# A change to a kernel

A Trainium2 kernel in raw Bass. Each change is traced through the code before it is run; then its result is given, and at the end why.

## The inputs

From the reference program:

~~~python
D_MODEL = 1024
BATCH = 1
SEQ = 512
DEPTH = 2
N_MEM = 256
EPS = 1e-6
HEAD_DIM = 128
RET_HEADS = D_MODEL // (2 * HEAD_DIM)
RET_DK = HEAD_DIM
RET_DV = HEAD_DIM
RET_CHUNK = 128
ROPE_BASE = 10000.0
HG_HEADS = D_MODEL // (2 * HEAD_DIM)
HG_DK = HEAD_DIM
HG_DV = HEAD_DIM
HG_CHUNK = 64
F_FLOOR = 1e-6
DSA_HEADS = D_MODEL // HEAD_DIM
DSA_HD = HEAD_DIM
DSA_BRANCHES = ((128, 1), (512, 4), (2048, 16))
DSA_BLOCK = 128
REL_BUCKETS = 32
REL_MAX_DIST = 2048
XA_HEADS = 4
XA_HD = D_MODEL // XA_HEADS
D_FF = ((8 * D_MODEL // 3 + 127) // 128) * 128
CONV_W = 3
N_EVEN = (DEPTH + 1) // 2
N_ODD = DEPTH // 2
EV_SIZES = (RET_HEADS * RET_DK, RET_HEADS * RET_DK, RET_HEADS * RET_DV, RET_HEADS * RET_DV,
            HG_HEADS * HG_DK, HG_HEADS * HG_DK, HG_HEADS * HG_DV, HG_HEADS * HG_DV)
EV_IN = sum(EV_SIZES)
EV_OUT = RET_HEADS * RET_DV + HG_HEADS * HG_DV
OD_IN = 3 * DSA_HEADS * DSA_HD
OD_OUT = DSA_HEADS * DSA_HD
HEAD_DIM_2 = 64
D_ATTN = D_MODEL // 2
def setup_inputs(seed=0):
    out = dict(first_inputs(seed))
    for name, value in second_inputs(seed + 1).items():
        if name != "x":
            out[name + "_2"] = value
    return out
def setup_inputs(seed=0):
    import zlib
    import numpy as np
    out = dict(_drawn_inputs(seed))
    spreads = {}
    factors = {'ev_ret_norm_g': 3.48,
     'ev_hg_norm_g': 3.3,
     'od_q_norm_g': 8.0,
     'od_k_norm_g': 8.0,
     'xa_norm_g': 8.0,
     'xa_mem_norm_g': 6.813,
     'xa_q_norm_g': 8.0,
     'xa_k_norm_g': 8.0,
     'ffn_conv_b': 4.454,
     'q_norm_g_2': 21.444,
     'k_norm_g_2': 8.0,
     'norm_ffn_g_2': 3.242,
     'pool_scale_2': 3.101}
    for name, (base, spread) in spreads.items():
        noise = np.random.default_rng([zlib.crc32(name.encode()), seed]).standard_normal(out[name].shape)
        drawn = base * np.exp(spread * noise) if base else spread * noise
        out[name] = jnp.asarray(drawn.astype(out[name].dtype))
    for name, factor in factors.items():
        out[name] = (out[name] * factor).astype(out[name].dtype)
    return out
~~~

## The kernel

This version passes the check below. Parts that the changes do not touch are left out, as marked.

~~~python
import contextlib
import math
import numpy as np
import concourse.bass as bass
from concourse import mybir
F32 = mybir.dt.float32
F32R = mybir.dt.float32r
I32 = mybir.dt.int32
ALU = mybir.AluOpType
ACT = mybir.ActivationFunctionType
AX = mybir.AxisListType
P = 128
S = 512
M = 256
D = 1024
KT = D // P
ST = S // P
FT = 22
EPS = 1e-6
# ... lines 20 to 42 left out
LAG = 3
# ... lines 44 to 89 left out
        self.base, self.off = 0, 0
# ... lines 91 to 101 left out
        self.eng, self.sem = eng, chain_sem
        self.job = Pos()
        self.unit = Pos()
        self.piece = Pos()
        self.ar = Pos()
        self.sq = Pos()
        self.stat = Pos()
        self.bc = Pos()
# ... lines 110 to 112 left out
        self.row = Pos()
# ... lines 114 to 117 left out
        self.pv = Pos()
# ... lines 119 to 129 left out
        before = {k: (pos.base, pos.off) for k, pos in self.all.items()}
# ... lines 131 to 135 left out
        for k, (base, off) in before.items():
# ... lines 137 to 140 left out
def program(nc, a, out, scratch):
    ctx = contextlib.ExitStack()
    with ctx:
        WS_T = 44
        base = (nc.sbuf_base + 31) // 32 * 32
        ws = ctx.enter_context(nc.sbuf_tensor("ws", [P, WS_T, S], F32))
        assert nc.sbuf_base - base == WS_T * S * 4
        wsr = nc.alloc_sbuf_tensor_at("wsr", [P, WS_T, S], F32R, offset=base)
        def sb(name, shape, dt=F32):
            return ctx.enter_context(nc.sbuf_tensor(name, shape, dt))
        def sem(name):
            return ctx.enter_context(nc.semaphore(name))
# ... lines 153 to 158 left out
        sq = sb("sq", [P, 2, 2, S])
# ... lines 160 to 174 left out
        fbc = sb("fbc", [8, 1])
        halves = sb("halves", [P, 2])
        neghalf = sb("neghalf", [P, 1])
        ms = sb("ms", [P, 32])
        rsq = sb("rsq", [P, 32])
        rsb = sb("rsb", [P, 32])
        gqk = sb("gqk", [P, 6])
        lbt = sb("lbt", [P, 24])
# ... lines 183 to 189 stand in the diff
        G = ctx.enter_context(nc.psum_tensor("G", [P, 4, S], F32))
        psS = ctx.enter_context(nc.psum_tensor("psS", [P, 2, S], F32))
        psT = ctx.enter_context(nc.psum_tensor("psT", [P, 2, S], F32))
        st = psS[:, 0, 0:64]
# ... lines 194 to 197 left out
        KX, MV, XQ, XP, XPT = 12, 16, 20, 28, 32
        MEMT, MH, ML = (0, 24), (4, 28), (8, 32)
        XOL, XOH = 0, 36
        OQ, OK, OV, OE, OP, OPT = 0, 8, 16, 24, 32, 36
        FQ, FK, FV, FP, CDEC, FNC, FPT, CX, CB, CC, PX_, PINV, PL = 0, 4, 8, 12, 42, 16, 24, 32, 34, 36, 38, 40, 42
        MG, GATE, MGH, MGL = 8, 16, 24, 32
# ... lines 204 to 211 left out
        at = 0
# ... lines 213 to 217 left out
        memt = [flat(at, 4).rearrange("p (k c) -> p k c", c=M) for at in MEMT]
        kx = flat(KX, 4).rearrange("p (k c) -> p k c", c=M)
# ... lines 220 to 234 left out
        job_done, job_free, piece_done = sem("job_done"), sem("job_free"), sem("piece_done")
        act_read = sem("act_read")
        sq_ready, sq_used = sem("sq_ready"), sem("sq_used")
        ms_ready, rs_ready = sem("ms_ready"), sem("rs_ready")
        cols_ready, rb_ready = sem("cols_ready"), sem("rb_ready")
# ... lines 240 to 242 left out
        s_done, mx_ready, p_exp, p_ready = sem("s_done"), sem("mx_ready"), sem("p_exp"), sem("p_ready")
        t_done, pt_ready = sem("t_done"), sem("pt_ready")
        x_in = [sem("x_in0"), sem("x_in1"), sem("x_in2"), sem("x_in3")]
        par_in, table_in = sem("par_in"), sem("table_in")
        mem_in, e_in, pinv_in = sem("mem_in"), sem("e_in"), sem("pinv_in")
        consts = sem("consts")
# ... lines 249 to 255 stand in the diff
        rs_done, rp_ready = sem("rs_done"), sem("rp_ready")
        mean_done, xc_ready = sem("mean_done"), sem("xc_ready")
        fw_in, fw_ready, f_act, c_ready = sem("fw_in"), sem("fw_ready"), sem("f_act"), sem("c_ready")
# ... lines 259 to 261 left out
        ln_in, ln_ready, scan_ready = sem("ln_in"), sem("ln_ready"), sem("scan_ready")
# ... lines 263 to 332 left out
        def _(pe):
# ... lines 334 to 374 left out
            def stats(kind, m, ntt=ST, npairs=4, st=st, added=None):
                if m == 0:
                    wait(pe, ms_ready, c.stat.v)
                if added is None:
                    pe.wait_ge(sq_ready, c.sq.v + 1)
                else:
                    pe.wait_ge(pair_ready, added)
                for tt in range(ntt):
                    for t in range(2 if added is None else 1):
                        lhs = sq[:, c.sq.p, t, tt * P:tt * P + P]
                        if kind == "all":
                            mm = pe.matmul(st[:, tt:tt + 1], lhs, ones[:, 0:1],
                                           start=(m == 0 and t == 0 and tt == 0),
                                           stop=(m == npairs - 1 and t == 1), skip_group_check=True)
                        elif kind == "pair":
                            col = m * ntt + tt
                            mm = pe.matmul(st[:, col:col + 1], lhs, ones[:, 0:1], start=(t == 0),
                                           stop=(t == 1 or added is not None))
                        elif kind == "tile":
                            col = (2 * m + t) * ntt + tt
                            mm = pe.matmul(st[:, col:col + 1], lhs, ones[:, 0:1], start=True, stop=True)
                        else:
                            col = ((2 * m + t) * ntt + tt) * 2
                            mm = pe.matmul(st[:, col:col + 2], lhs, halves[:, 0:2], start=True, stop=True)
                mm.then_inc(sq_used, 1)
                c.sq.off += 1
                if m == npairs - 1:
                    c.stat.off += 1
# ... lines 403 to 447 left out
            def first_jobs(spread_out=True, halves_in=False):
                def first(k):
# ... lines 450 to 457 left out
                if halves_in:
                    pe.wait_ge(w0_ready, 1)
                    take_job()
                    end_job(two_tiles(h_op, range(KT), operand=first))
                    c.unit.off += 1
                else:
# ... lines 464 to 476 stand in the diff
                        wait(pe, pt_ready, c.row.v + (r - 1))
                        for kt in range(nk(r)):
                            mm = pe.transpose(psT[:, r % 2, kt * P:kt * P + P], probs(r)[:, kt * P:kt * P + P],
                                              ident[:])
                        mm.then_inc(t_done, 1)
# ... lines 482 to 487 stand in the diff
                        if r % (ST * per_job) == ST * per_job - 1:
                            end_job(mm)
                c.row.off += rows
                c.lay.off += 1
            h_op, a_op = (hH, hL), (aH, aL)
            m_ops = [(mH[l], mL[l]) for l in range(2)]
            od_op = (wsr[:, OQ:OQ + KT, :], wsr[:, OK:OK + KT, :])
# ... lines 495 to 517 left out
            def bias_rows(part):
                if part == 0:
                    pe.wait_ge(b33_in, 32)
                    pe.wait_ge(b33_mask, 1)
                    pe.wait_ge(ms_ready, c.stat.v)
# ... lines 523 to 530 left out
            for l in range(2):
# ... lines 532 to 648 left out
                else:
# ... lines 650 to 703 left out
                    def score(r):
# ... lines 705 to 709 left out
                    for s_ in range(32 + PV_LAG):
                        if s_ < 32:
                            wait(pe, mx_ready, c.row.v + (s_ - 1))
                            score(s_).then_inc(s_done, 1)
# ... lines 714 to 723 left out
                        if r >= 0:
                            h, qt = r // ST, r % ST
                            pe.wait_ge(pt_ready, c.row.v + (r + 1))
                            if qt == 0:
                                pe.wait_ge(job_free, values + 2 + 2 * (h // 2))
                                if h > 1:
                                    pe.wait_ge(pv_free, c.pv.v + h - 1)
# ... lines 731 to 741 left out
                for j in range(8):
                    if j < 4:
                        plain(m_ops[l], w=M)
                    else:
                        token_major(m_ops[l], ntt=2)
                    if j == 0:
                        total()
                    if j == 1:
# ... lines 750 to 762 stand in the diff
                        mm = pe.matmul(psS[:, r % 2, 0:M], ws[:, XQ + 2 * h + t, qt * P:qt * P + P],
                                       kx[:, 2 * h + t, :], start=(t == 0), stop=(t == 1))
                    return mm
                def pv(h, qt):
                    for t in range(2):
                        for kt in range(2):
                            mm = pe.matmul(G[:, c.job.p * 2 + t, qt * P:qt * P + P],
# ... lines 770 to 776 stand in the diff
                first_jobs()
                stats("half", 0, npairs=1)
                pe.wait_ge(fw_ready, c.lay.v - 2)
                take_job()
                for k in range(KT):
                    for n, (w, h) in enumerate(((fH, hH), (fH, hL), (fL, hH))):
                        mm = pe.matmul(G[:, c.job.p * 2, :], w[:, k * 8:k * 8 + P], h[:, k, :],
# ... lines 784 to 933 left out
        def _(act):
            c = Counts(act, act_chain)
            activation = nc.scalar.activation
            def split(done=job_done, count=None):
                g = c.unit
                act.wait_ge(raw_in[g.p], (g.base + (g.off - g.p)) * 8 + 16)
                if count is not None:
                    act.wait_ge(done, count)
                activation(wH[:, g.p, :], raw[:, g.p, :], ACT.Copy).then_inc(wh_ready, 1)
                g.off += 1
            def step(read=None, unit=True):
                act.wait_ge(job_done, c.job.v + 1)
                g = G[:, c.job.p * 2:c.job.p * 2 + 2, :]
                if read:
                    read(g)
                c.job.off += 1
                if unit:
                    split(job_done, c.job.v)
            def square(src, w=S):
                wait(act, sq_used, c.sq.v - 1)
                activation(sq[:, c.sq.p, :, 0:w], src, ACT.Square).then_inc(sq_ready, 1)
                c.sq.off += 1
            def store(dst, func):
                def read(g):
                    activation(dst, g, func).then_inc(act_read, 1)
                    c.ar.off += 1
                return read
# ... lines 961 to 963 left out
                    activation(oH[k], src(k) if src else tn[:, k % 2, 0:w], ACT.Copy).then_inc(nh_ready, 1)
                    c.nrm.off += 1
# ... lines 966 to 972 stand in the diff
                for jj in range(4):
                    if pieces:
                        for n in range(2):
                            act.wait_ge(piece_done, c.piece.v + 1)
                            c.piece.off += 1
                            split(piece_done, c.piece.v)
# ... lines 979 to 988 left out
            def attention(rows, nk, probs, exp, copy, out_h, per_job, between=None):
                n_out = 0
                def out():
                    nonlocal n_out
                    step(store(out_h(n_out), ACT.Copy), unit=False)
                    n_out += 1
                for s_ in range(rows + LAG):
                    if s_ < rows:
                        act.wait_ge(mx_ready, c.row.v + (s_ + 1))
                        exp(s_).then_inc(p_exp, 1)
                    r = s_ - LAG
# ... lines 1000 to 1006 stand in the diff
                        out()
                out()
                c.row.off += rows
                c.lay.off += 1
            def exp_plain(r, p_):
                return activation(p_, p_, ACT.Exp, bias=mxt[:, r % 4:r % 4 + 1], accum_out=den[:, r % 4:r % 4 + 1])
            def copy_rows(pt, at=lambda r: (r // ST, r % ST), n=None):
# ... lines 1014 to 1019 left out
            def ffn(l, gain):
                def pair_step(i):
                    act.wait_ge(job_free, c.job.v + 3)
                    if l is not None:
                        for t in range(2):
                            ins = activation(sq[:, 0, t, :], tn[:, t, :], ACT.Identity,
                                             bias=par1[:, l, bass.ds(i * 2 + (P1["cb"][0] + t), 1)],
                                             scale=par1[:, l, bass.ds(i * 2 + (P1["cw"][0] + 2 * FT + t), 1)])
                        ins.then_inc(act_y, 1)
# ... lines 1029 to 1070 left out
            def bias_exps():
# ... lines 1072 to 1078 left out
                act.dma_start(scratch.rearrange("h (p w) -> h p w", w=E_W + 1)[:, :, 0:E_W],
                              bs.unsqueeze(1).to_broadcast([8, P, E_W])).then_inc(bias_out, 16)
# ... lines 1081 to 1083 left out
            for l in range(2):
                if l == 0:
# ... lines 1086 to 1093 left out
                    act.wait_ge(ln_in, 1)
# ... lines 1095 to 1104 left out
                    for h in range(4):
                        activation(ws[:, ZA + h, :], ws[:, CUM + h, :], ACT.Exp)
                        activation(ws[:, ZB + h, :], ws[:, CUM + h, :], ACT.Exp, scale=-1.0).then_inc(he_exp, 1)
# ... lines 1108 to 1110 left out
                    for n in range(24, 32):
                        act.wait_ge(hs_done, n + 1)
                        b, h = psS[:, n % 2, :], n % 4
                        if n < 28:
                            ins = activation(hsx1[:, h], b.rearrange("p (k q) -> p k q", q=P)[:, 0:2, :], ACT.Copy)
# ... lines 1116 to 1121 stand in the diff
                    for m in range(2):
                        c.job.off += 1
                        act.wait_ge(job_free, c.job.v + 2)
                        square(ws[:, OS2 + 2 * m:OS2 + 2 * m + 2, :])
                    heads(h_tiles[4:8])
                else:
# ... lines 1128 to 1133 left out
                    probs = lambda r: ws[:, OP + r % 4, 0:(r % ST + 1) * P]
# ... lines 1135 to 1139 left out
                    def head_out(h):
                        act.wait_ge(pv_done, c.pv.v + h + 1)
                        activation(wsr[:, OQ + h, :], G[:, 1 + 2 * (h % 2), :], ACT.Copy).then_inc(pvh_ready, 1)
                    value_half(0)
                    for s_ in range(32 + LAG):
                        if s_ < 32:
                            act.wait_ge(mx_ready, c.row.v + (s_ + 1))
                            exp_plain(s_, probs(s_)).then_inc(p_exp, 1)
                        r = s_ - LAG
                        if r >= 0:
                            act.wait_ge(t_done, c.row.v + (r + 1))
# ... lines 1151 to 1156 stand in the diff
                            elif s_ == last[3] + 1:
                                value_half(1)
                        if s_ >= 9 and s_ % 4 == 1:
# ... lines 1160 to 1163 left out
                    c.pv.off += 8
                residual(mem=l, begun=l == 1)
                for j in range(8):
                    step((lambda g: square(g[:, :, 0:M], M)) if j < 4 else None)
# ... lines 1168 to 1180 stand in the diff
                act.dma_start(ws[:, PINV:PINV + 2, :], a["pool_inv"].rearrange("p (a b) -> p a b", b=S))\
                    .then_inc(pinv_in, 16)
                act.dma_start(fwr[:], a["units"][bass.ds(l * UNITS_2 + (sum(UNITS_1) + 10), 1)]
                              .rearrange("u p (k c) -> p (u k) c", c=P)[:, 0:KT, 0:8]).then_inc(fw_in, 16)
                step(square)
                step(square)
# ... lines 1187 to 1193 left out
                def half_square(t):
                    act.wait_ge(job_done, c.job.v + 1)
                    if t == 0:
                        wait(act, sq_used, c.sq.v - 1)
                        activation(sq[:, c.sq.p, 0, :], G[:, c.job.p * 2, :], ACT.Square).then_inc(act_read, 1)
                        c.ar.off += 1
                    else:
                        activation(sq[:, c.sq.p, 1, :], G[:, c.job.p * 2, :], ACT.Square).then_inc(sq_ready, 1)
# ... lines 1202 to 1221 left out
                probs = lambda r: ws[:, FP + r % 4, 0:(fox_row(r)[1] + 1) * P]
# ... lines 1223 to 1260 left out
                activation(wsr[:, CC:CC + 2, :], ws[:, CX:CX + 2, :], ACT.Copy).then_inc(cvh_ready, 1)
# ... lines 1262 to 1275 left out
        def _(dve):
            c = Counts(dve, dve_chain)
            V = nc.vector
            def split():
                g = c.unit
                dve.wait_ge(wh_ready, g.v + 1)
                V.tensor_tensor(wL[:, g.p, :], raw[:, g.p, :], wH[:, g.p, :].bitcast(F32), ALU.subtract)\
                    .then_inc(wl_ready, 1)
                g.off += 1
            def step(read=None, unit=True, act_too=False):
                dve.wait_ge(job_done, c.job.v + 1)
                if act_too:
                    dve.wait_ge(act_read, c.ar.v + 1)
                    c.ar.off += 1
                g = G[:, c.job.p * 2:c.job.p * 2 + 2, :]
                if read:
# ... lines 1292 to 1298 stand in the diff
            def store(dst, form=lambda g: g, mul=None):
                def read(g):
                    if mul is None:
                        V.tensor_copy(dst, form(g)).then_inc(job_free, 1)
                    else:
                        V.tensor_scalar(dst, form(g), mul, None, ALU.mult).then_inc(job_free, 1)
                return read
            quarters = lambda g: g.rearrange("p a (b c) -> p (a b) c", c=256)
            def squared(m, read):
                def both(g):
                    dve.wait_ge(sq_ready, c.sq.v + (m + 1))
                    read(g)
                return both
            def rstd(pairs, cols, count):
                c.sq.off += pairs
                dve.wait_ge(sq_used, c.sq.v)
                V.tensor_scalar(ms[:, 0:cols], st[:, 0:cols], 1.0 / count, EPS, ALU.mult, ALU.add).then_inc(ms_ready, 1)
                c.stat.off += 1
                dve.wait_ge(rs_ready, c.stat.v)
            def fold(m):
                a_, b_ = (c.sq.off + m) % 2, (c.sq.off + m + 1) % 2
                if m:
                    dve.wait_ge(sq_ready, c.sq.v + m + 1)
                    if m > 1:
                        dve.wait_ge(sq_used, c.sq.v + m - 1)
                    V.tensor_tensor(sq[:, a_], sq[:, a_], sq[:, b_], ALU.add).then_inc(sq_used, 1)
                if m == 3:
                    dve.wait_ge(sq_used, c.sq.v + 3)
                    V.tensor_tensor(sq[:, a_, 0, :], sq[:, a_, 0, :], sq[:, a_, 1, :], ALU.add).then_inc(sum_ready, 1)
# ... lines 1328 to 1332 left out
            def rstd_raw(pairs, dst, dup, count):
                n = 32 // (4 * dup)
                rows = lambda t: t[:, 0:32].rearrange("p (n c) -> p n c", n=n)
# ... lines 1336 to 1359 left out
                def read(g):
                    for tt in range(ST):
                        ins = V.tensor_scalar(dst[:, tt, :], quarters(g)[:, tt, :], rbc[:, tt * dup:tt * dup + 1],
                                              None, ALU.mult)
                    ins.then_inc(job_free, 1)
                return read
            def scaled(dst):
                def read(g):
                    V.tensor_tensor(dst, g, rb_pair, ALU.mult).then_inc(job_free, 1)
                return read
            def columns(first, n=ST):
                wait(dve, rb_ready, c.bc.v - 1)
                V.tensor_copy(wide[:, c.bc.p, 0:n], rsb[:, first:first + n]).then_inc(cols_ready, 1)
                c.bc.off += 1
# ... lines 1374 to 1378 left out
            def norm(src, gain, w=S, tiles=range(KT)):
                dve.wait_ge(rb_ready, c.bc.v)
# ... lines 1381 to 1386 left out
            def half_step(read, unit=False):
                dve.wait_ge(job_done, c.job.v + 1)
                read(G[:, c.job.p * 2, :]).then_inc(job_free, 1)
# ... lines 1390 to 1392 left out
            def residual(pieces=False, mem=None, gain=None, begun=False):
                for jj in range(4):
# ... lines 1395 to 1397 left out
                    def add(g):
# ... lines 1399 to 1411 left out
                    if mem is not None and jj == 0:
                        split()
                        rstd(4, 2, D)
                        columns(0, 2)
                    else:
                        fold(jj)
# ... lines 1418 to 1424 stand in the diff
                    def tail(g):
                        V.tensor_tensor(out_l(n_out), g, out_h(n_out).bitcast(F32), ALU.subtract).then_inc(job_free, 1)
                    step(tail, unit=False, act_too=True)
                    n_out += 1
                for s_ in range(rows + 2):
                    if s_ < rows:
                        dve.wait_ge(s_done, c.row.v + (s_ + 1))
                        row(s_)
                    r = s_ - 1
                    if 0 <= r < rows:
# ... lines 1435 to 1440 stand in the diff
                out()
                c.row.off += rows
                c.lay.off += 1
            def row_max(r, src):
                return V.tensor_reduce(mxt[:, r % 4:r % 4 + 1], src, AX.X, ALU.max, negate=True)
            def ffn(l, gain, before=None):
                def pair_step(i):
                    step(scaled(tn[:]), unit=False)
                    split()
                    if l is not None:
                        dve.wait_ge(act_y, c.hd.v + 1)
                        for tap, lag in ((1, 1), (0, 2)):
                            for t in range(2):
                                w = par1[:, l, bass.ds(i * 2 + (P1["cw"][0] + tap * FT + t), 1)]
                                ins = V.scalar_tensor_tensor(sq[:, 0, t, lag:S], tn[:, t, 0:S - lag], w,
# ... lines 1456 to 1458 left out
                        ins.then_inc(taps_ready, 1)
# ... lines 1460 to 1465 left out
                    split()
                rstd(4, ST, D)
# ... lines 1468 to 1474 stand in the diff
                if before:
                    before()
# ... lines 1477 to 1487 left out
            def bias_rows(part):
# ... lines 1489 to 1491 left out
                else:
# ... lines 1493 to 1498 left out
                    V.tensor_tensor(bb, bb, bm.unsqueeze(1).to_broadcast([8, 3, E_W]), ALU.subtract).then_inc(bias_sub, 1)
            m4, lb, oml = lbt[:, 12:16], lbt[:, 16:20], lbt[:, 20:24]
            def bounds():
                c.link(V.tensor_tensor(m4, colx("lb", 0, 4), colx("lb", 4, 4), ALU.max))
                c.link(V.tensor_tensor(m4, m4, colx("lb", 8, 4), ALU.max))
                V.tensor_tensor(lbt[:, 0:12].rearrange("p (r h) -> p r h", r=3),
                                colx("lb", 0, 12).rearrange("p (r h) -> p r h", r=3),
                                m4.unsqueeze(1).to_broadcast([P, 3, 4]), ALU.subtract).then_inc(lb_sub, 1)
# ... lines 1507 to 1556 left out
            for l in range(2):
                if l == 0:
                    def rotary(dst):
                        def read(g):
                            p0, p1 = slice(0, 64), slice(64, P)
                            V.tensor_tensor(dst, g, rot_c.unsqueeze(1).to_broadcast([P, 2, S]), ALU.mult)
                            V.tensor_tensor(tn[p0], g[p1], rot_s[p1].unsqueeze(1).to_broadcast([64, 2, S]), ALU.mult)
                            ins = V.tensor_tensor(tn[p1], g[p0], rot_s[p0].unsqueeze(1).to_broadcast([64, 2, S]), ALU.mult)
                            ins.then_inc(job_free, 1)
                            dve.wait_ge(job_free, c.job.v + 3)
                            c.link(V.tensor_tensor(dst, dst, tn[:], ALU.add))
                        return read
                    rb0 = tn[:, 0, :]
                    def by_rb(at):
                        def read(g):
                            V.tensor_tensor(ws[:, at:at + 2, :], g, rb0.unsqueeze(1).to_broadcast([P, 2, S]), ALU.mult)\
                                .then_inc(job_free, 1)
                        return read
                    def forget(jj):
# ... lines 1576 to 1578 left out
                        for t in range(2):
                            h = 2 * jj + t
                            ins = V.tensor_scalar(f2[:, t, :], f2[:, t, :], oml[:, h:h + 1], lb[:, h:h + 1],
# ... lines 1582 to 1585 left out
                    for j in range(12):
# ... lines 1587 to 1600 left out
                            bias_rows(j - 2)
                        if j == 2:
                            bounds()
# ... lines 1604 to 1610 stand in the diff
                        if s_ < 16:
                            h, jb = s_ // 4, s_ % 4
                            w = S - jb * P
# ... lines 1614 to 1619 left out
                    for h in range(4):
                        dve.wait_ge(mean_done, h + 1)
                        V.scalar_tensor_tensor(ws[:, XC + h, :], psS[:, h % 2, :], -1.0 / P, ws[:, OS + h, :],
                                               ALU.mult, ALU.add).then_inc(xc_ready, 1)
                    def head_norm(src, gain, gate, to=None):
                        rstd(2, 16, P)
                        first = c.bc.off
                        columns(0)
                        for h in range(4):
                            if h < 3:
                                columns(4 * h + 4)
                            dve.wait_ge(rb_ready, c.bc.v - (1 if h < 3 else 0))
# ... lines 1632 to 1639 left out
                    for h in range(4):
                        ins = V.tensor_tensor_scan(ws[:, CUM + h, :], ws[:, RST, :], ws[:, CUM + h, :], 0.0,
                                                   ALU.mult, ALU.add)
                    ins.then_inc(scan_ready, 1)
# ... lines 1644 to 1668 left out
                    for lev in range(7):
                        for h in range(4):
# ... lines 1671 to 1677 left out
                            if lev < 6:
                                b = psS[:, n % 2, :].rearrange("p (k q) -> p k q", q=P)
                                d = ws[:, DD + h, :].rearrange("p (k q) -> p k q", q=P)
                                if lev == 0:
                                    ins = V.tensor_tensor(d, b, hmask[:, 0:1, :].to_broadcast([P, 4, P]), ALU.mult)
                                else:
                                    wait(dve, hm_ready, n - 3)
                                    ins = V.copy_predicated(d, hmask[:, lev:lev + 1, :].bitcast(I32)
                                                            .to_broadcast([P, 4, P]), b)
                                ins.then_inc(hm_ready, 1)
# ... lines 1688 to 1696 left out
                else:
                    rstd(4, ST, D)
                    by_token(1)
                    for j in range(9):
                        if j < 4:
                            step(squared(j, store(ws[:, OK + 2 * j:OK + 2 * j + 2, :])))
                        elif j < 8:
                            if j == 4:
                                rstd_raw(4, rsb, 1, P)
                                first = c.bc.off
# ... lines 1707 to 1711 left out
                        if 5 <= j <= 8:
                            dve.wait_ge(rb_ready, c.bc.v)
                            for h in (2 * j - 10, 2 * j - 9):
                                ins = V.tensor_tensor(ws[:, OK + h, :], ws[:, OK + h, :], psT[:, (first + h) % 2, :], ALU.mult)
                            if j < 8:
                                for h in (2 * j - 8, 2 * j - 7):
                                    columns(4 * h)
                            else:
                                ins.then_inc(keys_ready, 1)
# ... lines 1721 to 1727 stand in the diff
                        h, qt = r // ST, r % ST
                        c.link(V.scalar_tensor_tensor(probs(r), psS[:, r % 2, 0:(qt + 1) * P], rsq[:, r:r + 1],
                                                      ws[:, OE + h, (3 - qt) * P:S], ALU.mult, ALU.add))
                        row_max(r, probs(r)).then_inc(mx_ready, 1)
                    def value_half(j, t):
                        def read(g):
                            for tt in (2 * t, 2 * t + 1):
                                ins = V.tensor_scalar(ov[:, tt, j * 256:j * 256 + 256],
                                                      g[:, (tt % 2) * 256:(tt % 2) * 256 + 256], rbc[:, tt:tt + 1],
                                                      None, ALU.mult)
                            return ins
                        half_step(read, unit=t == 1)
                    def head_out(h):
                        dve.wait_ge(pvh_ready, c.pv.v + h + 1)
# ... lines 1742 to 1744 left out
                    for s_ in range(32 + 2):
# ... lines 1746 to 1749 left out
                        if 0 <= r < 32:
                            dve.wait_ge(p_exp, c.row.v + (r + 1))
# ... lines 1752 to 1770 left out
                def add_pair(j, w):
                    dve.wait_ge(sq_ready, c.sq.v + j + 1)
                    s2 = sq[:, (c.sq.off + j) % 2]
                    V.tensor_tensor(s2[:, 0, 0:w], s2[:, 0, 0:w], s2[:, 1, 0:w], ALU.add).then_inc(pair_ready, 1)
                for j in range(8):
# ... lines 1776 to 1780 left out
                    if j < 4:
                        add_pair(j, M)
                    if 1 <= j <= 4:
                        norm(lambda k: x[:, k, :], lambda k: col1(l, "xa", k), tiles=range(2 * j - 2, 2 * j))
# ... lines 1785 to 1813 stand in the diff
                else:
                    ffn(1, lambda k: col2("mix", k), lambda: second_gains(par2[:, 0:1, :], fb[:, 0:1]))
            with c.repeat(2, chain=CHAIN_2, **LAYER) as l:
                rstd(4, ST, D)
                by_token(2)
                columns(0)
                step(squared(0, store(ws[:, FK:FK + 2, :])))
# ... lines 1821 to 1839 left out
                V.tensor_tensor_scan(ws[0:8, CDEC, :], ones[0:8, 0:1].to_broadcast([8, S]), ft(3), 0.0,
                                     ALU.mult, ALU.add).then_inc(c_ready, 1)
                rstd_part_scaled(rsq[:, 0:16])
                dve.wait_ge(rb_ready, c.bc.v)
                V.tensor_tensor(ws[:, FK, :], ws[:, FK, :], psT[:, 0, :], ALU.mult).then_inc(k0_ready, 1)
                column_pairs(8)
                step(tokens(ws[:, FV:FV + 4, 0:256], 2))
                dve.wait_ge(rb_ready, c.bc.v)
# ... lines 1848 to 1854 stand in the diff
                    n = (qt + 1) * P
                    col = ((h // 2) * 4 + qt) * 2 + h % 2
                    if r in (0, 8):
                        dve.wait_ge(c_in[r // 8], (c.lay.v - 2) * 16)
                    c.link(V.scalar_tensor_tensor(probs(r), psS[:, r % 2, 0:n], rsq[:, col:col + 1],
                                                  ws[:, FNC + h, 0:n], ALU.mult, ALU.add))
                    own = ws[:, FP + r % 4, qt * P:n]
                    c.link(V.tensor_tensor(own, own, causal[:], ALU.add))
                    row_max(r, probs(r)).then_inc(mx_ready, 1)
                def half(read, unit=False):
                    dve.wait_ge(job_done, c.job.v + 1)
                    read(G[:, c.job.p * 2, :]).then_inc(job_free, 1)
# ... lines 1867 to 1879 left out
                def half_values(t):
                    def read(g):
                        for i in range(2):
                            tt = 2 * t + i
                            ins = V.tensor_scalar(ws[:, FV + tt, 256:512], g[:, i * 256:i * 256 + 256],
                                                  rbc[:, tt * 2:tt * 2 + 1], None, ALU.mult)
                        return ins
# ... lines 1887 to 1889 left out
                def half_keys(t):
                    k_ = ws[:, FK + 2 + t, :]
                    dve.wait_ge(rb_ready, c.bc.v)
# ... lines 1893 to 1954 left out
                for jj in range(4):
                    def pools(g):
                        dve.wait_ge(act_read, c.ar.v + 1)
                        c.ar.off += 1
                        for t in range(2):
                            ins = V.scalar_tensor_tensor(ws[:, MG + 2 * jj + t, :], g[:, t, :], col2("ps", 2 * jj + t),
# ... lines 1961 to 1965 left out
                for tap, lag in ((2, 0), (1, 1), (0, 2)):
                    for t in range(2):
                        w = col2("cw", tap * 2 + t)
                        if lag == 0:
                            ins = V.tensor_scalar(y[:, t, :], z[:, t, :], w, None, ALU.mult)
                        else:
                            ins = V.scalar_tensor_tensor(y[:, t, lag:S], z[:, t, 0:S - lag], w, y[:, t, lag:S],
# ... lines 1973 to 1979 left out
                def branch(unit):
                    for jj in range(4):
                        def gated(g):
# ... lines 1983 to 1988 left out
                            ins = V.tensor_tensor(o, o, sq[:, c.mg.p], ALU.add)
                            ins.then_inc(mg_ready, 1)
# ... lines 1991 to 2000 left out
        def _(pool):
            c = Counts(pool, pool_chain)
            W = nc.gpsimd
            W.memset(ident[:], 0.0).then_inc(pool_chain, 1)
            c.chain.off += 1
            W.memset(ones[:], 1.0).then_inc(consts, 1)
            W.memset(neghalf[:], -0.5).then_inc(consts, 1)
            pool.wait_ge(pool_chain, 1)
# ... lines 2009 to 2017 stand in the diff
                for k in range(len(oH)):
                    pool.wait_ge(nh_ready, c.nrm.v + 1)
                    W.tensor_tensor(oL[k], src(k) if src else tn[:, k % 2, 0:w], oH[k].bitcast(F32), ALU.subtract).then_inc(nl_ready, 1)
# ... lines 2021 to 2033 left out
            def level_sums():
                pool.wait_ge(tn_ready, c.nrm.v + 4)
                pool.wait_ge(t4_ready, 1)
                for i, half in enumerate((8, 16, 32, 64, 128)):
                    if i:
                        pool.wait_ge(tb_ready, i)
                    pair = sums[half // 2].rearrange("p h (n two) -> p h n two", two=2)
                    W.tensor_tensor(sums[half], pair[:, :, :, 0], pair[:, :, :, 1], ALU.mult).then_inc(tb_ready, 1)
            rstd(rsb, ST)
            for l in range(2):
# ... lines 2044 to 2051 left out
                else:
                    rstd(rsb, 32)
                    rstd(rsq, 32)
# ... lines 2055 to 2061 stand in the diff
                    rstd(rsb, ST)
            c.job.off = sum(JOBS_1)
            c.lay.off = 3
            c.sq.off, c.bc.off, c.row.off, c.piece.off = 0, 0, 0, 0
            with c.repeat(2, chain=CHAIN_P, job=JOBS_2, stat=6, hd=FT // 2, lay=1, mg=8, mh=4):
                rstd(rsb, ST)
                rstd(rsb, 16)
# ... lines 2069 to 2072 left out
                pool.wait_ge(kv_ready, c.lay.v + 1)
# ... lines 2074 to 2085 left out
                W.tensor_tensor(pb[64:P], pb[64:P], u[64:P], ALU.subtract).then_inc(pd_ready, 1)
# ... lines 2087 to 2094 left out
                for jj in range(4):
                    pool.wait_ge(mgh_ready, c.mh.v + 1)
                    W.tensor_tensor(wsr[:, MGL + 2 * jj:MGL + 2 * jj + 2, :], ws[:, MG + 2 * jj:MG + 2 * jj + 2, :],
                                    wsr[:, MGH + 2 * jj:MGH + 2 * jj + 2, :].bitcast(F32), ALU.subtract).then_inc(mgl_ready, 1)
# ... lines 2099 to 2131 left out
        both = np.zeros((P, UNIT), np.float32)
# ... lines 2133 to 2167 left out
~~~

## The check

Each version is built for the chip and then run in the instruction-level simulator with its race detector on. The run must end, and the outputs must be finite and agree with the reference within bounds. A version can fail by a data race, a semaphore race, a deadlock, NaN or inf, wrong values, a read of memory that it has not written, or a refusal by the build. The simulator fills memory that was never written with NaN and refuses most reads of bytes that still belong to an earlier tile.

## Change 1, to the kernel above

~~~diff
--- before.py
+++ after.py
@@ -183,7 +183,7 @@
         mxt = sb("mxt", [P, 4])
         den = sb("den", [P, 4])
         rden = sb("rden", [P, 4])
-        tick = sb("tick", [P, 1])
+        tick = sb("tick", [P, 4])
         fwr = sb("fwr", [P, KT, 8])
         fH = sb("fH", [P, FW], F32R)
         fL = nc.alloc_sbuf_tensor_at("fL", [P, FW], F32R, offset=hmask_at + 4 * P * 4)
@@ -249,7 +249,7 @@
         dve_chain, act_chain, pool_chain = sem("dve_chain"), sem("act_chain"), sem("pool_chain")
         kv_ready, keys_ready = sem("kv_ready"), sem("keys_ready")
         out_done = sem("out_done")
-        pair_ready = sem("pair_ready")
+        pair_ready, last_ready = sem("pair_ready"), sem("last_ready")
         g_in, half_in, w0_round, w0_ready, rot_in = (sem("g_in"), sem("half_in"), sem("w0_round"), sem("w0_ready"),
                                                      sem("rot_in"))
         b_done, b_read = sem("b_done"), sem("b_read")
@@ -464,13 +464,17 @@
                     plain(h_op, operand=first)
                 c.rw.off += 8
                 plain(h_op, operand=second)
-            def attention(rows, nk, probs, score, pv, per_job, scores_read):
+            def attention(rows, nk, probs, score, pv, per_job, scores_read, l, keys_read):
                 pe.wait_ge(kv_ready, c.lay.v + 1)
-                pe.wait_ge(ms_ready, c.stat.v)
+                pe.wait_ge(ms_ready, keys_read + 2)
                 for s_ in range(rows + PV_LAG):
                     if s_ < rows:
+                        if s_ == 12:
+                            pe.wait_ge(last_ready, l + 1)
                         wait(pe, scores_read, c.row.v + (s_ - 1))
                         score(s_).then_inc(s_done, 1)
+                    if s_ == 1:
+                        stats("pair", 3, st=G[:, c.job.p * 2 + 1, :])
                     r = s_ - LAG
                     if 0 <= r < rows:
                         pe.wait_ge(p_ready, c.row.v + (r + 1))
@@ -482,6 +486,8 @@
                     r = s_ - PV_LAG
                     if r >= 0:
                         pe.wait_ge(pt_ready, c.row.v + (r + 1))
+                        if r == 0:
+                            pe.wait_ge(ms_ready, keys_read + 4)
                         if r % (ST * per_job) == 0:
                             take_job()
                         mm = pv(r // ST, r % ST)
@@ -750,13 +756,15 @@
                         spread()
                     if 1 <= j <= 4:
                         stats("pair", j - 1, ntt=2, added=7 * l + j)
+                keys_read = c.stat.v
                 for j in range(4):
                     plain(h_op, operand=normed if j == 0 else None)
                     spread(w=M)
                     if j:
-                        stats("pair", j - 1, added=7 * l + 4 + j)
+                        pe.wait_ge(ms_ready, c.stat.v)
+                        stats("pair", j - 1, npairs=j, st=st if j < 3 else G[:, c.job.p * 2, :],
+                              added=7 * l + 4 + j)
                 c.nrm.off += 8
-                stats("pair", 3)
                 def score(r):
                     h, qt = r // ST, r % ST
                     for t in range(2):
@@ -770,7 +778,7 @@
                                            xv[:, kt, h * 256 + t * P:h * 256 + t * P + P],
                                            xpt[:, h % 2, kt, qt * P:qt * P + P], start=(kt == 0), stop=(kt == 1))
                     return mm
-                attention(16, lambda r: 2, lambda r: ws[:, XP + r % 4, 0:M], score, pv, 1, p_exp)
+                attention(16, lambda r: 2, lambda r: ws[:, XP + r % 4, 0:M], score, pv, 1, p_exp, l, keys_read)
                 residual(xo_op, operand=stored(c.job.off))
                 ffn()
             with c.repeat(2, **LAYER):
@@ -966,7 +974,6 @@
             h_tiles = [hH[:, k, :] for k in range(KT)]
             def residual(pieces=False, mem=None, gain=None, begun=False):
                 if mem is not None:
-                    act.dma_start(memt[mem], a["mem"]).then_inc(mem_in, 16)
                     act.wait_ge(mem_in, 16 * (mem + 1))
                     for m in range(4):
                         square(memt[mem][:, 2 * m:2 * m + 2, :], M)
@@ -1000,7 +1007,7 @@
                     if r >= 0:
                         act.wait_ge(t_done, c.row.v + (r + 1))
                         copy(r).then_inc(pt_ready, 1)
-                    if between and s_ == rows - LAG:
+                    if between and s_ == 3:
                         between()
                     h = (s_ - PV_LAG) // ST - 1
                     if (s_ - PV_LAG) % ST == 0 and h >= 0 and h % per_job == per_job - 1:
@@ -1116,6 +1123,7 @@
                         else:
                             ins = activation(ws[:, SX2 + h, :], b, ACT.Copy)
                         ins.then_inc(hc_ready, 1)
+                    act.dma_start(memt[0], a["mem"]).then_inc(mem_in, 16)
                     step()
                     in_place(GG + 2, ACT.Silu)
                     heads(h_tiles[0:4], src=lambda k: ws[:, RO + k, :])
@@ -1151,6 +1159,8 @@
                             copy(r).then_inc(pt_ready, 1)
                         if s_ == 1:
                             value_half(1)
+                        elif s_ == 20:
+                            act.dma_start(memt[1], a["mem"]).then_inc(mem_in, 16)
                         for last in (FILL_V2, FILL_V3):
                             if s_ == last[1] + 1:
                                 value_half(0)
@@ -1168,13 +1178,15 @@
                     if 1 <= j <= 4:
                         heads(h_tiles[2 * j - 2:2 * j])
                 for j in range(4):
-                    step(square)
+                    step(square, unit=j < 3)
+                    if j == 2:
+                        activation(tick[:, 2 + l:3 + l], neghalf[:], ACT.Exp)
                 xprobs = lambda r: ws[:, XP + r % 4, 0:M]
                 def exp(r):
                     return activation(xprobs(r), psS[:, r % 2, 0:M], ACT.Exp, bias=mxt[:, r % 4:r % 4 + 1],
                                       scale=rsq[:, r:r + 1], accum_out=den[:, r % 4:r % 4 + 1])
                 attention(16, None, xprobs, exp, copy_rows(xpt, n=2),
-                          lambda m: wsr[:, XOH + 2 * m:XOH + 2 * m + 2, :], 1)
+                          lambda m: wsr[:, XOH + 2 * m:XOH + 2 * m + 2, :], 1, lambda: split(job_done, c.job.v))
                 residual(gain=lambda k: col1(l, "ffn", k))
                 ffn(l, (lambda k: col1(1, "mix", k)) if l == 0 else (lambda k: col2("mix", k)))
             with c.repeat(2, chain=2, **LAYER) as l:
@@ -1292,7 +1304,7 @@
                     read(g)
                 else:
                     dve.wait_ge(job_free, c.job.v + 2)
-                    V.memset(tick[:], 0.0).then_inc(job_free, 1)
+                    V.memset(tick[:, 0:1], 0.0).then_inc(job_free, 1)
                 c.job.off += 1
                 if unit:
                     split()
@@ -1418,7 +1430,7 @@
                         split()
                     if mem is not None and jj == 1:
                         norm(lambda k: memt[mem][:, k, :], lambda k: col1(mem, "mem", k), M)
-            def attention(rows, probs, row, out_h, out_l, per_job):
+            def attention(rows, probs, row, out_h, out_l, per_job, between):
                 n_out = 0
                 def out():
                     nonlocal n_out
@@ -1435,6 +1447,7 @@
                         dve.wait_ge(p_exp, c.row.v + (r + 1))
                         c.link(V.reciprocal(rden[:, r % 4:r % 4 + 1], den[:, r % 4:r % 4 + 1]))
                         V.tensor_scalar(probs(r), probs(r), rden[:, r % 4:r % 4 + 1], None, ALU.mult).then_inc(p_ready, 1)
+                    between(s_)
                     h = (s_ - PV_LAG) // ST - 1
                     if (s_ - PV_LAG) % ST == 0 and h >= 0 and h % per_job == per_job - 1:
                         out()
@@ -1468,7 +1481,7 @@
                 columns(0)
                 spread_rms()
                 dve.wait_ge(job_free, c.job.v + 2)
-                V.memset(tick[:], 0.0)
+                V.memset(tick[:, 0:1], 0.0)
                 per_chain = 1 if l is not None else 0
                 with c.repeat(FT // 2, job=2, unit=2, hd=1, chain=per_chain) as i:
                     pair_step(i)
@@ -1604,7 +1617,7 @@
                         elif j == 3:
                             c.link(V.tensor_copy(rb0, psT[:, 0, :]))
                             bias_sums()
-                    V.memset(tick[:], 0.0).then_inc(ln_in, 1)
+                    V.memset(tick[:, 0:1], 0.0).then_inc(ln_in, 1)
                     dve.wait_ge(table_in, 16)
                     n_out = 0
                     for s_ in range(17):
@@ -1721,7 +1734,7 @@
                                 rstd_raw(4, rsq, 1, P)
                     dve.wait_ge(keys_ready, 1)
                     dve.wait_ge(job_free, c.job.v + 2)
-                    V.memset(tick[:], 0.0).then_inc(kv_ready, 1)
+                    V.memset(tick[:, 0:1], 0.0).then_inc(kv_ready, 1)
                     dve.wait_ge(e_in, 16)
                     probs = lambda r: ws[:, OP + r % 4, 0:(r % ST + 1) * P]
                     def row(r):
@@ -1785,29 +1798,54 @@
                 rstd(4, 8, 256)
                 first = c.bc.off
                 columns(0, 2)
-                for j in range(4):
-                    if j < 3:
-                        columns(2 * j + 2, 2)
-                    def queries(g):
+                def queries(j):
+                    def read(g):
                         for t in range(2):
                             ins = V.tensor_scalar(ws[:, XQ + 2 * j + t, :], g[:, t, :],
                                                   gqk[:, 1 + 2 * l + t:2 + 2 * l + t], None, ALU.mult)
                         ins.then_inc(job_free, 1)
-                    step(squared(j, queries))
-                    if j < 3:
-                        add_pair(j, S)
-                    dve.wait_ge(rb_ready, c.bc.v - (1 if j < 3 else 0))
-                    ins = V.tensor_tensor(kx[:, 2 * j:2 * j + 2, :], kx[:, 2 * j:2 * j + 2, :],
-                                          psT[:, (first + j) % 2, 0:M].unsqueeze(1).to_broadcast([P, 2, M]), ALU.mult)
+                    return squared(j, read)
+                def key_scale(j):
+                    return V.tensor_tensor(kx[:, 2 * j:2 * j + 2, :], kx[:, 2 * j:2 * j + 2, :],
+                                           psT[:, (first + j) % 2, 0:M].unsqueeze(1).to_broadcast([P, 2, M]), ALU.mult)
+                def query_norm(j):
+                    dve.wait_ge(sq_used, c.sq.v + j + 1)
+                    at = st if j < 2 else G[:, pv_slot * 2 + j - 2, :]
+                    V.tensor_scalar(ms[:, 4 * j:4 * j + 4], at[:, 4 * j:4 * j + 4], 1.0 / 256, EPS, ALU.mult, ALU.add)\
+                        .then_inc(ms_ready, 1)
+                    c.stat.off += 1
+                norms = c.stat.v
+                pv_slot = c.job.p
+                for j in range(3):
+                    columns(2 * j + 2, 2)
+                    step(queries(j))
+                    add_pair(j, S)
+                    dve.wait_ge(rb_ready, c.bc.v - 1)
+                    ins = key_scale(j)
+                    if j:
+                        query_norm(j - 1)
                 ins.then_inc(kv_ready, 1)
-                rstd(4, 16, 256)
                 xprobs = lambda r: ws[:, XP + r % 4, 0:M]
                 def row(r):
+                    if r % 4 == 0:
+                        dve.wait_ge(rs_ready, norms + r // 4 + 1)
                     c.link(row_max(r, psS[:, r % 2, 0:M]))
                     V.tensor_tensor(mxt[:, r % 4:r % 4 + 1], mxt[:, r % 4:r % 4 + 1], rsq[:, r:r + 1], ALU.mult)\
                         .then_inc(mx_ready, 1)
+                def between(s_):
+                    if s_ == 1:
+                        query_norm(2)
+                    elif s_ == 2:
+                        step(queries(3), unit=False)
+                        dve.wait_ge(rb_ready, c.bc.v)
+                        key_scale(3).then_inc(last_ready, 1)
+                    elif s_ == 3:
+                        query_norm(3)
+                    elif s_ == 4:
+                        split()
+                        c.sq.off += 4
                 attention(16, xprobs, row, lambda m: wsr[:, XOH + 2 * m:XOH + 2 * m + 2, :],
-                          lambda m: wsr[:, XOL + 2 * m:XOL + 2 * m + 2, :], 1)
+                          lambda m: wsr[:, XOL + 2 * m:XOL + 2 * m + 2, :], 1, between)
                 residual(gain=lambda k: col1(l, "ffn", k))
                 if l == 0:
                     ffn(0, lambda k: col1(1, "mix", k))
@@ -1848,7 +1886,7 @@
                 V.tensor_tensor(ws[:, FK + 1, :], ws[:, FK + 1, :], psT[:, 1, :], ALU.mult).then_inc(keys_ready, 1)
                 dve.wait_ge(job_free, c.job.v + 2)
                 dve.wait_ge(keys_ready, c.lay.v - 1)
-                V.memset(tick[:], 0.0).then_inc(kv_ready, 1)
+                V.memset(tick[:, 0:1], 0.0).then_inc(kv_ready, 1)
                 probs = lambda r: ws[:, FP + r % 4, 0:(fox_row(r)[1] + 1) * P]
                 def row(r):
                     h, qt = fox_row(r)
@@ -2009,9 +2047,9 @@
             W.affine_select(out=ident[:], in_=ident[:], compare_op=ALU.not_equal, fill=1.0, base=0,
                             pattern=[[-1, P]], channel_multiplier=1).then_inc(consts, 1)
             pool.wait_ge(consts, 5)
-            def rstd(dst, cols):
+            def rstd(dst, cols, at=0):
                 pool.wait_ge(ms_ready, c.stat.v + 1)
-                W.tensor_tensor(dst[:, 0:cols], ms[:, 0:cols], neghalf[:].to_broadcast([P, cols]), ALU.pow)\
+                W.tensor_tensor(dst[:, at:at + cols], ms[:, at:at + cols], neghalf[:].to_broadcast([P, cols]), ALU.pow)\
                     .then_inc(rs_ready, 1)
                 c.stat.off += 1
             def tails(oH, oL, w=S, src=None):
@@ -2055,7 +2093,8 @@
                 norm(m_h[l], m_l[l], M)
                 norm()
                 rstd(rsb, 8)
-                rstd(rsq, 16)
+                for j in range(4):
+                    rstd(rsq, ST, ST * j)
                 rstd(rsb, ST)
                 ffn()
                 if l == 0:
~~~

### Trace

**Step 1. Inventory, in diff order.**
- `tick` grows from [P,1] to [P,4], 12 bytes per partition.
- New semaphore `last_ready`.
- PE `attention` gains `l, keys_read`. It waits `ms_ready, keys_read + 2` on entry, `last_ready` at s_ 12 and `ms_ready, keys_read + 4` before the first `pv`. It also runs `stats("pair", 3, ...)` at s_ 1 into a G bank.
- PE query loop: each stats call becomes its own group, with m=2 going to a G bank.
- ACT `residual` loses the `mem` DMA. That DMA moves into layer 0 (`memt[0]`) and to s_ 20 of layer 1 (`memt[1]`).
- ACT `between` moves to s_ 3 and cross attention now passes it a split. An Exp on `tick[:, 2+l]` is added.
- DVE tick memsets are narrowed to column 0.
- DVE `attention` calls `between(s_)`. The fourth query job, the fourth key scaling and norms 2 and 3 move inside it.
- Pool `rstd` takes `at`, and four small calls replace `rstd(rsq, 16)`.

**Step 2. Statistics counts.** Do PE, DVE and Pool agree on `stat`? PE calls use `npairs=j` with m=j-1 for j=1,2,3, so each adds one, and the m=3 call with npairs=4 adds the fourth. DVE runs `query_norm` four times with `c.stat.off += 1`. Pool runs `rstd(rsq, ST, ST * j)` four times. All add 4. Row r waits `norms + r // 4 + 1`, so row 0 needs one result, row 8 three and row 12 four. Columns r of `rsq` are therefore ready before use. ACT reads `rsq[:, r]` behind `mx_ready`, which row r raises after that wait.

**Step 3. Banks of the statistics.** `st` is `psS[:, 0, 0:64]`. m=0 and m=1 write columns 0-3 and 4-7 there. PE waits `ms_ready, c.stat.v` before each, so norm 0 is read before m=1 writes. Score 0 overwrites bank 0 of psS only after `keys_read + 2`, when norms 0 and 1 have been read.

For m=2 the target is G bank 2p, where p is the slot after four jobs. Four jobs over two slots return to DVE's `pv_slot`. Query jobs 0 and 2 used slot p. `pair_ready` number 7l+7 comes from `add_pair(2)`, which DVE issues after `queries(2)` and which waits on ACT's square of job 2. Both readers of slot p are finished. Columns 8-11 are written and `at[:, 8:12]` is read.

For m=3 the target is bank 2p+1, columns 12-15, also idle. The first `pv` waits `keys_read + 4`. These banks close.

**Step 4. The sq slots.** ACT's fourth square waits `sq_used` at base+2, meaning stats m=1 is done, and writes that slot. PE's m=3 call has `added` None, so it waits `sq_ready` base+4 and sums both halves. DVE keeps `c.sq.off` unchanged until s_ 4, so `squared(3, ...)` waits base+4 and `query_norm(3)` waits `sq_used` base+4. This is consistent.

**Step 5. Progress.** DVE s_ 0 needs score 0 and `rs_ready` norms+1. DVE s_ 1 raises `p_ready` 1, then norm 2 needs stats m=2, already issued before attention. At s_ 2 it needs job 3 and the fourth spread, both issued by PE before attention. At s_ 3 it needs stats m=3, issued at PE s_ 1. At s_ 4 `split()` needs ACT's split at its s_ 3, which waits on `t_done` 1 and job 3's `job_done`. PE's `last_ready` wait at s_ 12 is met from DVE s_ 2. No cycle shows.

**Step 6. kx and XQ.** Rows 0-11 read `kx` tiles 0-5 and XQ tiles 0-5, covered by `kv_ready` on the third `key_scale`. Rows 12-15 read tiles 6 and 7, covered by `last_ready`, l+1 = 1 then 2.

**Step 7. psT.** `key_scale(3)` reads `psT[:, (first + j) % 2, 0:M]`. It used to finish before `kv_ready`, so before any attention transpose. Now it runs at DVE s_ 2. Can a transpose reach that bank first?

DVE order by hand:
- s_ 1: row(1) raises mx 2, then probs 0 scaled, `p_ready` 1.
- s_ 2: row(2) raises mx 3, probs 1 scaled, `p_ready` 2, then `step(queries(3))`, then `key_scale(3)` raising `last_ready`.

PE order:
- s_ 3: score(3) behind `p_exp` 2, then transposes of r=0 into `psT[:, 0, 0:256]` behind `p_ready` 1; the `pt_ready` wait is row base - 1.
- s_ 4: score(4) behind `p_exp` 3, which follows mx 3, then transposes of r=1 into `psT[:, 1, 0:256]` behind `p_ready` 2 and `pt_ready` row base + 0.

None of these waits is raised by `key_scale(3)` or by anything DVE issues after it. The first that is comes at PE s_ 5, where `p_exp` 4 follows mx 4 from DVE s_ 3. The `last_ready` wait stands only at s_ 12.

**Step 8. Does the parity of `first` save it?** With (first+3)%2 = 0, the r=0 transposes share the bank. With 1, the r=1 transposes do. Bytes 0:256 columns overlap exactly in either case. The spread result can be replaced by transposed probabilities before DVE reads it, and this is likely in time too, since two PSUM-source `tensor_scalar` passes over 512 columns stand between `p_ready` 2 and `key_scale(3)`. The Trainium skill's PSUM page also makes a TensorE write with a VectorE read on one bank and quadrant a collision. The order is missing on every schedule.

**Step 9. The memory DMAs.** `memt[1]` covers tiles 24-27, the OE rows of heads 0-3, read by rows 0-15. At ACT s_ 20 the exp has waited for mx 21, so those reads are over. `memt[0]` covers tiles 0-3; the layer 0 map is left out, so its occupants there cannot be judged.

**Step 10. Remaining places.** The tick column written by ACT is disjoint from DVE's column 0. Pool's `rsq` and `ms` slices match `query_norm`'s 4j columns. Other callers of the changed `attention` signatures, if any, are in omitted lines.

**Step 11. Weighing.** Counts, G banks and progress hold. The unordered pair is PE's early attention transposes against DVE's late read of the last spread in psT. It occurs in the first cross attention of layer 0, before any output exists. Wrong scores in head 3 would follow, but the race detector should meet the access pair first. The forecast is a data race.

Verdict before the run: it fails with a data race (chance of passing: 5 in 100).

### Result

The version failed with a data race.

~~~text
PsumBankConflict: PSUM bank conflict (core 0): DVE READ(psT) and the earlier PE WRITE(psT) both use PSUM bank 6, partitions 0-31, and nothing orders them: the earlier instruction is PE instruction #2074 and engine DVE is only synchronized with PE instructions through #2070.
Prior Instruction I-2612 :  PE Matmult out=[dt.float32@psT_set+128:[[1024, 128], [1, 128]]] in=[dt.float32@ident_set:[[128, 128], [1, 128]], dt.float32@ws_set+14464:[[22528, 128], [1, 128]]] start_tensor_calc=True stop_tensor_calc=True is_transpose=True tile_size=(128, 128) tile_position=(0, 0)  update:S[t_done]++1
Current Instruction I-12968 : DVE TensorTensor wait:S[rb_ready]>=15 out=[dt.float32@ws_set+7680:[[22528, 128], [1, 512]]] in=[dt.float32@ws_set+7680:[[22528, 128], [1, 512]], dt.float32@psT_set:[[1024, 128], [0, 2], [1, 256]]] op=AluOpType.mult  update:S[last_ready]++1
~~~

## Trying a fix

Step 7 found it: PE #2074 is row 0's second transpose into `psT` bank 0, PSUM bank 6; DVE I-12968 is `key_scale(3)`. PE must wait for `last_ready` by `s_ == LAG`, before its first transpose, instead of 12, which also covers either parity of `first`.

~~~diff
--- before.py
+++ after.py
@@ -470,5 +470,5 @@
                 for s_ in range(rows + PV_LAG):
                     if s_ < rows:
-                        if s_ == 12:
+                        if s_ == LAG:
                             pe.wait_ge(last_ready, l + 1)
                         wait(pe, scores_read, c.row.v + (s_ - 1))
~~~

PE now reaches every transpose and scores 12 to 15 after `key_scale(3)`. DVE raises `last_ready` at its step 2, needing score 2, `p_exp` 2, the fourth query job and its square, all independent of PE step 3, so no cycle forms. Counts and space stay the same. The main risk is a fault hidden so far, such as the moved `memt[0]` DMA, whose tiles' earlier readers stand partly in left-out lines. Chance of passing: 83 in 100.

The patched version passed the check.

The pass confirms that a wait from `s_ == LAG` orders both early transposes behind `key_scale(3)`; the patched version was not run on a chip. It cures the fault. As placed, it also holds back score(3), which reads neither `psT` nor key tiles 6 and 7; the same wait between that score and the transposes would be enough. The pass also covers the moved `memt[0]` DMA, for the checker only.

## Why change 1 failed

Two engines' accesses to one PSUM bank and quadrant need an order: the race message and the Trainium skill's PSUM page both rest on that. Before the change the fourth key multiply itself raised `kv_ready`, which PE awaits before any attention transpose. By that page an overlap on the chip raises a collision and can give wrong reads; even without overlap the transpose can replace the key factors first.

The trace in hindsight. The forecast was right. Steps 7 and 8 decided it and hold: they found the late read, the early transposes and the missing order. The message settles the parity left open in step 8 for the first cross attention, in layer 0: (first+3)%2 = 0. Step 8's "likely in time too" was a guess about timing, which the run does not test for the chip. Step 9's doubt about `memt[0]` and step 10's about other callers rested on left-out lines; the patched version keeps both edits, so its pass settles them for the checker only.

To carry over. When an access to a shared PSUM bank is moved past the semaphore that used to open the next phase, check every access by another engine to the same bank and quadrant, reads too, against its new place. A new wait guarding only the moved instruction's result does not hold back the accesses that come before that wait.
